# A change to a kernel

A Trainium2 kernel in raw Bass. Each change is traced through the code before it is run; then its result is given, and at the end why.

## The inputs

From the reference program:

~~~python
D_MODEL = 1024
BATCH = 1
SEQ = 256
DEPTH = 1
N_MOD = 6
EPS = 1e-6
GM_CHUNK = 128
GM_HEAD = 128
GM_GROUPS = D_MODEL // GM_HEAD
GM_WIDTH = GM_GROUPS * GM_HEAD
SSM_INNER = 2 * D_MODEL
SSM_HEAD_DIM = 64
SSM_HEADS = SSM_INNER // SSM_HEAD_DIM
SSM_GROUPS = 8
SSM_STATE = 128
SSM_CONV = 4
SSM_CHUNK = 128
CONV_DIM = SSM_INNER + 2 * SSM_GROUPS * SSM_STATE
D_FF = 4 * D_MODEL
IN_SIZES = (GM_WIDTH, GM_WIDTH, SSM_INNER, CONV_DIM, SSM_HEADS, D_MODEL, D_MODEL)
IN_WIDTH = sum(IN_SIZES)
DEPTH_2 = 2
N_MIXERS = 3
D_FF_2 = 2816
LN_EPS = 1e-5
DEEPNORM_ALPHA = (2 * DEPTH_2) ** 0.25
DEEPNORM_BETA = (8 * DEPTH_2) ** -0.25
A_HEADS = 8
A_HEAD_DIM = D_MODEL // A_HEADS
MOBA_BLOCK = 256
MOBA_TOPK = 3
MOBA_Q_CHUNK = 32
REL_BUCKETS = 32
REL_MAX_EXACT = REL_BUCKETS // 2
REL_MAX_DIST = 128
POOL_WINDOWS = (2, 4, 8, 16)
POOL_GROUP = D_MODEL // len(POOL_WINDOWS)
C_HEADS = 4
C_HEAD_DIM = D_MODEL // C_HEADS
C_CONV = 4
C_CHUNK = 64
_drawn_inputs = setup_inputs
def setup_inputs(seed=0):
    out = dict(first_inputs(seed))
    for name, value in second_inputs(seed + 1).items():
        if name != "x":
            out[name + "_2"] = value
    return out
def setup_inputs(seed=0):
    import zlib
    import numpy as np
    out = dict(_drawn_inputs(seed))
    spreads = {}
    factors = {'b_mod': 3.4,
     'gm_norm_w': 22.004,
     'gm_bs': 4.761,
     'conv_b': 8.0,
     'd_skip': 6.682,
     'ssm_norm_w': 6.571,
     'rel_bias_2': 4.799}
    for name, (base, spread) in spreads.items():
        noise = np.random.default_rng([zlib.crc32(name.encode()), seed]).standard_normal(out[name].shape)
        drawn = base * np.exp(spread * noise) if base else spread * noise
        out[name] = jnp.asarray(drawn.astype(out[name].dtype))
    for name, factor in factors.items():
        out[name] = (out[name] * factor).astype(out[name].dtype)
    return out
~~~

## The kernel

This version passes the check below. Parts that the changes do not touch are left out, as marked.

~~~python
import concourse.bass as bass
from concourse import mybir
from contextlib import ExitStack
F32 = mybir.dt.float32
F32R = mybir.dt.float32r
ACT = mybir.ActivationFunctionType
ALU = mybir.AluOpType
AX = mybir.AxisListType
P = 128
T = 256
TT = T // P
D = 1024
KD = D // P
# ... lines 14 to 19 left out
LN_EPS = 1e-5
# ... lines 21 to 82 left out
COUNTED = {
    "activated": ("relu2", "glu"),
    "operand": ("relu2", "glu"),
# ... lines 86 to 90 left out
def before(sem, stage):
    mixed = 4 if sem == "operand" else 0
# ... lines 93 to 100 left out
    for stage, g, p in DENSE:
# ... lines 102 to 129 left out
def two_blocks(nc, panels, x_in, c_in, cols_in, heads_in, ws_in, bs_in, wdt_in, rel_in, onehot_in, inv_in,
               skew, out):
    ctx = ExitStack()
    with ctx:
# ... lines 134 to 141 left out
        part = sb("part", [P, 2, T])
# ... lines 143 to 226 left out
        banks = ctx.enter_context(nc.psum_tensor("banks", [P, 2 * BANKS, CHUNK], F32))
# ... lines 228 to 237 left out
        vec_step = sem("vec_step")
        S = {n: sem(n) for n in (
            "x_loaded params_loaded c_loaded late_loaded consts_ready c_silu c_zero "
            "v_folded x_folded rel_hi rel_split v_log mod_used mod_summed mod_rowed mod_turned mod_taken ws_loaded dt_got silu_done mix_sum "
            "norm_whole stat_log mean_sum x_early squares stat_sums stat_var stat_root stat_mean norm_part norm_centred norm_y norm_hi norm_lo norm_x "
            "ident_r_ready "
            "sgu_vn sgu_vt sgu_vcopy sgu_mix sgu_y sgu_hi sgu_lo ws_masked "
            "wdt_hi wdt_lo dt_raw dt_y dt_exp dt_one dt_ln dt_ea dt_a pick_set bs_clear bs_rounded bs_split y_log cum_done cum_got cum_hi cum_lo "
            "cb_done cb_copied xt_done xdt_done row_done exp_done never_set m_done y_done y_skip "
            "y_gated y_sq y_sums y_var y_root y_f y_hi y_lo "
# ... lines 248 to 254 stand in the diff
        ev8 = ev[:, :, :, :].rearrange("p a b t -> p (a b) t")
        def mod_bank(j):
            k = MOD_ORDER.index(j)
            return MOD_AT[k % 2 if k < 4 else 0]
        def decay(n):
            flat = ev[:, :, :, :].rearrange("p a b t -> p (a b t)")
            return flat[:, n % 2 * 6 * P:(n % 2 + 1) * 6 * P]
        def mod_rows(j):
            k = MOD_ORDER.index(j)
            if k == len(MOD_ORDER) - 1:
                return part[:, :, :].rearrange("p a t -> p (a t)")
# ... lines 266 to 268 left out
        def stat_bank(stage):
            if stage in ("x", "v"):
                return {"x": 4, "v": 7}[stage]
            return BANKS * ((FIRST_GROUP[INDEX[stage] + 1] - 1) % 2)
# ... lines 273 to 324 left out
        def run(eng, s, split, take_up):
            kb, n, kind = STAGES[s][1:4]
            if kb == 8:
                def body(g, u, turn):
                    split(*ahead(s, g, u, turn, 0))
# ... lines 330 to 332 left out
                    elif last:
                        split(*ahead(s, g, u, turn, 1), halves=(0,))
                        take_up(s, g, (FIRST_GROUP[s] + u) % 2)
                        split(*ahead(s, g, u, turn, 1), halves=(1,))
                    else:
                        split(*ahead(s, g, u, turn, 1))
# ... lines 339 to 341 left out
            for q in range(FIRST_PANEL[s], FIRST_PANEL[s + 1]):
# ... lines 343 to 345 left out
                if a < PANELS and not alone:
                    split(a, a % RAW, a % SPLIT, raw_turn(a), halves=(0,) if last else (0, 1))
# ... lines 348 to 350 left out
                if a < PANELS and last and not alone:
                    split(a, a % RAW, a % SPLIT, raw_turn(a), halves=(1,))
        def split_after(split, stage_name, half):
            q = FIRST_PANEL[INDEX[stage_name] + 1] - 1 + SPLIT
            if q < PANELS:
                split(q, *raw_place(q), halves=(half,))
        @block.sync
        def _(sp):
            sp.dma_start(c_f[:, :], c_in).then_inc(S["c_loaded"], 16)
            sp.dma_start(rel[0:32, :], rel_in).then_inc(S["rel_loaded"], 16)
            sp.dma_start(onehot[:, :], onehot_in).then_inc(S["rel_loaded"], 16)
            sp.dma_start(cols[:, :], cols_in).then_inc(S["params_loaded"], 16)
            sp.dma_start(xb, x_in).then_inc(S["x_loaded"], 16)
            for r in range(RAW):
                sp.dma_start(raw[:, r, :], panels[r]).then_inc(loaded[r], 16)
            for q in range(RAW, len(PLAN) + RAW):
                name, g, p = PLAN[q - RAW]
                if name == "mod" and MOD_ORDER.index(g) < ROWS:
                    sp.wait_ge(S["mod_used"], 2 * MOD_ORDER.index(g) + p + 1)
                elif name == "mod":
                    sp.wait_ge(S["mod_summed"], 2 * (MOD_ORDER.index(g) - ROWS) + p + 1)
                else:
                    sp.wait_ge(panel_lo, 2 * (AT[name, g, p] + 1))
                sp.dma_start(raw[:, q % RAW, :], panels[q]).then_inc(loaded[q % RAW], 16)
            def refill(n, r):
                sp.wait_ge(panel_lo, 2 * (RAW * n + r - RAW - MODS + 1))
                sp.dma_start(raw[:, r, :], panels[RAW * n + r]).then_inc(loaded[r], 16)
            whole = PANELS + MODS
            with sp.Fori(len(PLAN) // RAW + 1, whole // RAW) as n:
                for r in range(RAW):
                    refill(n, r)
# ... lines 382 to 388 stand in the diff
        @block.gpsimd
        def _(pool):
            pool.memset(c_r[:, :, :], 0.0).then_inc(S["c_zero"], 1)
            pool.memset(ident[:, :], 0.0).then_inc(S["consts_ready"], 1)
            pool.memset(ones[:, :], 1.0).then_inc(S["consts_ready"], 1)
            pool.memset(mean_w[:, :], 1.0 / D).then_inc(S["consts_ready"], 1)
            pool.memset(gmean_w[:, :], 1.0 / T).then_inc(S["consts_ready"], 1)
            pool.memset(tri[:, :], 1.0).then_inc(S["consts_ready"], 1)
            pool.wait_ge(S["consts_ready"], 5)
            pool.affine_select(out=ident[:, :], in_=ident[:, :], compare_op=ALU.not_equal, fill=1.0,
                               base=0, pattern=[[-1, P]], channel_multiplier=1).then_inc(S["consts_ready"], 1)
# ... lines 400 to 420 left out
            pool.tensor_tensor(bs_r[32:33, :], bs[32:33, :], bs_r[32:33, :], ALU.subtract).then_inc(S["bs_split"], 1)
            pool.wait_ge(S["bs_split"], 1)
            pool.wait_ge(S["squares"], 2 * KD)
            pool.tensor_tensor(sq[:, 0:4, :], sq[:, 0:4, :], sq[:, 4:8, :], ALU.add).then_inc(S["v_folded"], 1)
            pool.wait_ge(S["v_folded"], 1)
            pool.tensor_tensor(sq[:, 0:2, :], sq[:, 0:2, :], sq[:, 2:4, :], ALU.add).then_inc(S["v_folded"], 1)
# ... lines 427 to 429 left out
            def y_lo(g):
                two = slice(2 * g, 2 * g + 2)
                pool.wait_ge(S["y_hi"], g + 1)
                pool.tensor_tensor(YB[:, two, 1, :], xbc[:, two, :], YB[:, two, 0, :], ALU.subtract)\
# ... lines 434 to 453 left out
            def add_first_group(n):
# ... lines 455 to 457 left out
                pool.wait_ge(S["squares"], KD * n + BANKS)
                pool.wait_ge(S["stat_sums"], n)
                total = part[:, :, :]
                for b in range(1, 5):
                    if b > 1:
                        pool.wait_ge(S["norm_part"], done + b - 1)
                    if b >= BANKS:
                        pool.wait_ge(S["squares"], KD * n + b + 1)
                    pool.tensor_tensor(total, XS[:, 0, :, :] if b == 1 else total, XS[:, b, :, :], ALU.add)\
                        .then_inc(S["norm_part"], 1)
            pool.wait_ge(half_used, 2 * FIRST_PANEL[INDEX["ff1"]])
            pool.dma_start(inv[:, :, :], inv_in).then_inc(S["inv_loaded"], 16)
            add_first_group(3)
            for i in range(6):
                if NORMED[i + 2] in SUMMED_AHEAD:
                    add_first_group(4 + i)
                if NORMED[i + 2] == "down2":
                    pool.wait_ge(half_used, 2 * FIRST_PANEL[INDEX["pool_in"]])
                    pool.memset(pu[:, :, 0:PAD], 0.0).then_inc(S["pads_clear"], 1)
                    pool.memset(pw[:, :, 0:PAD], 0.0).then_inc(S["pads_clear"], 1)
                if i < 5:
                    pool.wait_ge(S["norm_lo"], KD * (4 + i))
                for m in range(KD if i < 5 else 0):
# ... lines 481 to 486 stand in the diff
                         blocks=range(BANKS)):
                def product(b, c):
                    acc = banks[:, BANKS * group_u + b, 0:T]
                    at = c * CHUNK + b * P
                    kk = k + c - chunks[0]
                    if ready is not None and b == 0:
                        ready(kk + 1)
                    pe.matmul(acc, w_lo[:, panel_slot, at:at + P], operand[:, kk, 0, :],
                              start=starts and c == chunks[0], stop=False)
                    pe.matmul(acc, w_hi[:, panel_slot, at:at + P], operand[:, kk, 1, :], start=False, stop=False)
                    return pe.matmul(acc, w_hi[:, panel_slot, at:at + P], operand[:, kk, 0, :],
                                     start=False, stop=stops and c == chunks[-1])
                def whole_block(c):
# ... lines 500 to 502 left out
                    for acc, at in accs:
                        pe.matmul(acc, w_lo[:, panel_slot, at:at + P], operand[:, kk, 0, :],
                                  start=starts and c == chunks[0], stop=False)
                        pe.matmul(acc, w_hi[:, panel_slot, at:at + P], operand[:, kk, 0, :], start=False, stop=False)
                    ready(kk + 1)
                    for acc, at in accs:
                        last = pe.matmul(acc, w_hi[:, panel_slot, at:at + P], operand[:, kk, 1, :], start=False,
                                         stop=stops and c == chunks[-1])
                    return last
                if each is not None:
                    pe.wait_ge(panel_lo, 2 * q + 1)
                    for b in blocks:
                        for c in range(4):
# ... lines 516 to 520 left out
                            elif c == 3:
# ... lines 522 to 540 left out
            def stage_k8(name, operand, ready=None, rounded=None):
                s = INDEX[name]
                def body(g, u, turn):
                    for p in range(2):
# ... lines 545 to 547 left out
                        if name == "pool_in" and g == 1 and p == 1:
                            products((FIRST_GROUP[s] + u) % 2, FIRST_PANEL[s] + 3, split_slot(s, u, p), operand, 4, False, True,
                                     each=S["pool_block"], blocks=POOL_BLOCKS)
                            continue
                        products((FIRST_GROUP[s] + u) % 2, FIRST_PANEL[s] + 2 * g + p, split_slot(s, u, p), operand, 4 * p,
# ... lines 553 to 568 left out
            def operand_of(name, blocks):
                return lambda k: pe.wait_ge(operand_lo, before("operand", INDEX[name]) + -(-k // blocks))
            def stage_long(name, operand, kb, ready):
                s = INDEX[name]
                for q in range(panels_of(STAGES[s])):
# ... lines 574 to 576 left out
                    for g, chunks in parts.items():
# ... lines 578 to 582 left out
                        products((FIRST_GROUP[s] + g) % 2, FIRST_PANEL[s] + q, (FIRST_PANEL[s] + q) % SPLIT, operand, k,
                                 k == 0, k + len(chunks) == kb, chunks=chunks,
                                 each=bank_done if k + len(chunks) == kb and by_bank(s, g) else None)
            def plan_half(q, half, operand, ready=None):
# ... lines 587 to 589 left out
                for h, bank in enumerate(PLAN_BANKS[stage, g]):
# ... lines 591 to 593 left out
                    for b in (2 * h, 2 * h + 1):
                        acc = banks[:, bank, b % 2 * T:b % 2 * T + T]
                        for c in (2 * half, 2 * half + 1):
# ... lines 597 to 600 left out
                            pe.matmul(acc, w_lo[:, q % SPLIT, at:at + P], operand[:, k, 0, :],
                                      start=p == 0 and c == 0 and b % 2 == 0, stop=False)
                            pe.matmul(acc, w_hi[:, q % SPLIT, at:at + P], operand[:, k, 1, :], start=False, stop=False)
                            last = pe.matmul(acc, w_hi[:, q % SPLIT, at:at + P], operand[:, k, 0, :], start=False,
# ... lines 605 to 629 left out
            def stats(n, mean, stage=None):
                b = stat_bank(stage)
                if stage in NORMED:
# ... lines 633 to 635 left out
                    def whole(at, i, start):
                        pe.wait_ge(S["norm_whole"], k + 1)
                        return pe.matmul(at, mean_w[:, :], part[:, i, :], start=start, stop=i == 0 and not start)
                    pe.wait_ge(bank_x, (BANKS - 1) * (k + 1))
                    if mean:
                        if not late:
                            whole(mean_at, 0, True)
                        pe.matmul(mean_at, mean_w[:, :], xb[:, KD - 2, :], start=late, stop=False)
                        pe.wait_ge(taken, FIRST_GROUP[INDEX[stage] + 1])
                        last = pe.matmul(mean_at, mean_w[:, :], xb[:, KD - 1, :], start=False, stop=not late)
                        if not late:
                            last.then_inc(S["mean_sum"], 1)
                    if not late:
                        whole(square_at, 1, True)
                    pe.wait_ge(S["squares"], KD * n + KD - 1)
                    pe.matmul(square_at, mean_w[:, :], sq[:, KD - 2, :], start=late, stop=False)
                    if late:
                        whole(mean_at, 0, False).then_inc(S["mean_sum"], 1)
                        whole(square_at, 1, False)
                    pe.wait_ge(S["squares"], KD * (n + 1))
# ... lines 656 to 664 left out
            def busy_border(stage):
                k, bank = NORMED.index(stage) + 1, stat_bank(stage) + 3
# ... lines 667 to 671 left out
                pe.wait_ge(S["norm_y"], KD * k + 1)
# ... lines 673 to 958 left out
            for n in range(2):
                pe.wait_ge(panel_lo, 2 * POOLED + n + 1)
                pe.wait_ge(taken, FIRST_GROUP[s] - 1 + n)
                pe.wait_ge(S["pool_lo"], n + 1)
                for b in POOL_BLOCKS if n else range(BANKS):
                    m = BANKS * (1 - n) + b
                    if n and b == 0:
                        pe.wait_ge(S["pool_lo"], 3)
# ... lines 967 to 975 left out
            def pool_ready(k):
# ... lines 977 to 979 left out
                else:
                    pe.wait_ge(S["pool_y_lo"], (BANKS - 1) * n + b + 1)
# ... lines 982 to 987 left out
        def _(act):
            def split(q, r, sl, turn, behind=None, halves=(0, 1)):
                for half in halves:
                    if half == 0:
                        act.wait_ge(loaded[r], 16 * turn + 16)
                    need(act, half_used, 2 * (q - SPLIT if behind is None else behind) + half + 1)
                    w = slice(half * PANEL // 2, (half + 1) * PANEL // 2)
                    act.activation(w_hi[:, sl, w], raw[:, r, w], ACT.Copy).then_inc(panel_hi, 1)
            def square(s, g, b):
# ... lines 997 to 1000 left out
                act.activation(sq[:, BANKS * g + b, :], xb[:, BANKS * g + b, :], ACT.Square).then_inc(S["squares"], 1)
# ... lines 1002 to 1005 left out
            def stage(name, post):
                run(act, INDEX[name], split, post)
            def nothing(s, g, G):
                pass
            def round_into(dest, blocks=BANKS):
                view = dest[:, :, 0, :].rearrange("p (g b) t -> p g b t", b=blocks)
                def post(s, g, G):
                    act.wait_ge(taken, FIRST_GROUP[s] + g + 1)
                    act.activation(view[:, g, :, :], ev[:, G, 0:blocks, :], ACT.Copy).then_inc(operand_hi, 1)
                return post
            def glu_post(s, g, G):
                need(act, operand_lo, before("operand", s) + g - 1)
# ... lines 1018 to 1020 left out
            def relu2_post(s, g, G):
                need(act, operand_lo, before("operand", s) + g - 1)
# ... lines 1023 to 1025 left out
            def squares_post(s, g, G):
                if by_bank(s, g):
                    act.preload_act_table_set("natural_log_exp_and_others")
                    for b in range(BANKS):
                        if b == BANKS - 1 and STAGES[s][0] in SUMMED_AHEAD:
                            split_after(split, STAGES[s][0], 0)
                        square(s, g, b)
                    return
                act.wait_ge(taken, FIRST_GROUP[s] + g + 1)
                act.activation(by_group(sq)[:, g, :, :], by_group(xb)[:, g, :, :], ACT.Square)\
                    .then_inc(S["squares"], BANKS)
            act.wait_ge(S["tiny_set"], 1)
            def load_table(func):
                act.activation(tiny[:, 1:2], tiny[:, 0:1], func).then_inc(act_step, 1)
            def root(n):
# ... lines 1041 to 1050 stand in the diff
                act.activation(st[:, 1, :], st[:, 1, :], ACT.Ln).then_inc(S["stat_log"], 1)
                act.wait_ge(S["stat_log"], n - 1)
                act.activation(st[:, 2, :], st[:, 1, :], ACT.Exp, scale=-0.5).then_inc(S["stat_root"], 1)
            def norm_rounded(k, src, bias, stage_name):
                for m in range(KD):
                    act.wait_ge(S["norm_y"], KD * k + m + 1)
                    if bias is None:
                        ins = act.activation(H[:, m, 0, :], src[:, m, :], ACT.Copy)
                    else:
                        ins = act.activation(H[:, m, 0, :], src[:, m, :], ACT.Identity, bias=bias[:, m:m + 1])
                    ins.then_inc(S["norm_hi"], 1)
                    if m == 3:
                        split_after(split, stage_name, 1)
# ... lines 1064 to 1067 left out
            for h in range(0, HEADS, 2):
                act.wait_ge(S["rev_done"], h + 1)
                act.activation(rev[:, h, :], banks[:, 1, :], ACT.Copy).then_inc(S["rev_copied"], 1)
            act.wait_ge(S["x_loaded"], 16)
            for half in range(2):
                act.activation(by_group(sq)[:, half, :, :], by_group(xb)[:, half, :, :], ACT.Square)\
                    .then_inc(S["squares"], BANKS)
# ... lines 1075 to 1077 left out
            act.activation(ident_r[:, :], ident[:, :], ACT.Copy).then_inc(S["ident_r_ready"], 1)
            act.wait_ge(S["late_loaded"], 32)
            act.activation(wdt_r[:, :, 0, :], wdt[:, :, :], ACT.Copy).then_inc(S["wdt_hi"], 1)
            def split_half(q, half):
                split(q, *raw_place(q), halves=(half,))
            def x_rounded(blocks):
                for m in blocks:
                    act.wait_ge(S["norm_y"], m + 1)
                    act.activation(H[:, m, 0, :], ev8[:, m, :], ACT.Identity, bias=mod[:, m:m + 1])\
# ... lines 1087 to 1101 left out
            def evict(dest, func, stage, g, h, scale=1.0):
                bank_ready(stage, g, h)
                at = BANKS * g + 2 * h
                act.activation(dest[:, at:at + 2, :].rearrange("p b t -> p (b t)"), banks[:, PLAN_BANKS[stage, g][h], :],
                               func, scale=scale).then_inc(half_taken[stage], 1)
            def v_squares(g, h):
                act.wait_ge(half_taken["v"], taken_count("v", g, h))
                at = BANKS * g + 2 * h
                act.activation(sq[:, at:at + 2, :], v_t[:, at:at + 2, :], ACT.Square).then_inc(S["squares"], 2)
            def first_taps(g, h):
# ... lines 1112 to 1114 left out
                for b in (2 * h, 2 * h + 1):
                    m = BANKS * g + b
                    w, c0 = COLS["conv_w"] + CONV * m + CONV - 1, COLS["conv_b"] + m
                    act.activation(ev[:, n % 2, b, :], banks[:, PLAN_BANKS["xbc", g][h], b % 2 * T:b % 2 * T + T],
                                   ACT.Identity, bias=cols[:, c0:c0 + 1], scale=cols[:, w:w + 1])\
# ... lines 1120 to 1126 left out
            def copy_turned(j):
                act.wait_ge(S["sgu_vt"], j + 1)
                act.activation(v_nat[:, 2 * j:2 * j + 2, :, :].rearrange("p m t d -> p (m t d)"),
                               banks[:, 5 + j % 3, :], ACT.Copy).then_inc(S["sgu_vcopy"], 1)
            def sgu_rounded(j):
                act.wait_ge(S["sgu_y"], j + 1)
                act.activation(YA[:, 2 * j:2 * j + 2, 0, :], u_t[:, 2 * j:2 * j + 2, :], ACT.Copy).then_inc(S["sgu_hi"], 1)
# ... lines 1134 to 1146 left out
            for q in range(AT["u", 0, 0], FILL):
# ... lines 1148 to 1155 left out
                if after == ("z", 2, 1):
                    act.wait_ge(S["cum_done"], 1)
                    act.activation(cum_r[:, :], banks[0:64, 6, 0:3 * P], ACT.Copy).then_inc(S["cum_hi"], 1)
# ... lines 1159 to 1187 left out
            def cb_copy(g):
# ... lines 1189 to 1191 left out
                act.activation(cb[:, g % 2, :], banks[:, 3, 0:3 * P], ACT.Copy).then_inc(S["cb_copied"], 1)
            def decays(n):
# ... lines 1194 to 1196 left out
                for r in range(2):
                    h = 2 * n + r
                    for t, (at, size) in enumerate(((0, T), (T, P))):
                        act.activation(decay(n)[:, 3 * P * r + at:3 * P * r + at + size],
                                       banks[:, 5 + r, at:at + size], ACT.Exp,
                                       bias=dtv[:, 4, t, h:h + 1]).then_inc(S["exp_done"], 1)
# ... lines 1203 to 1216 left out
            def y_hi(g):
                act.wait_ge(S["y_f"], 2 * (g + 1))
                act.activation(YB[:, 2 * g:2 * g + 2, 0, :], xbc[:, 2 * g:2 * g + 2, :], ACT.Copy).then_inc(S["y_hi"], 1)
# ... lines 1220 to 1243 left out
            for q in range(AT["branch_ssm", 0, 0], len(DENSE)):
# ... lines 1245 to 1248 left out
                for half in range(2):
                    if p == 3:
                        view = MX[:, BANKS * g + 2 * half:BANKS * g + 2 * half + 2, 0, :]
                        act.wait_ge(S["mix_sum"], 2 * g + half + 1)
                        act.activation(view, ev8[:, BANKS * g + 2 * half:BANKS * g + 2 * half + 2, :], ACT.Copy, scale=0.5)\
                            .then_inc(operand_hi, 1)
                if n == 1:
                    y_roots(7, 1)
                if n < 4:
                    y_hi(4 + n)
            stage("out", squares_post)
            border_root(2, False, "out")
            norm_rounded(1, ev8, mod[:, 24:32], "out")
            stage("ff1", relu2_post)
            stage("ff2", squares_post)
            border_root(3, False, "ff2")
# ... lines 1265 to 1276 stand in the diff
                norms[0] += 1
            def feed_forward(i, last=False):
                load_table(ACT.Silu)
                stage(f"gu{i}", glu_post)
                stage(f"down{i}", squares_post)
                layer_norm(f"down{i}", last)
            feed_forward(0)
            stage("qk", nothing)
            def exps(h):
                act.wait_ge(S["s_max"], h + 1)
                pr = probs[:, h % 4, :]
                act.activation(pr[:, 0:P], pr[:, 0:P], ACT.Exp, bias=sm[:, h, 2:3], accum_out=sm[:, h, 4:5])\
                    .then_inc(S["p_exp"], 1)
                act.activation(pr[:, P:3 * P], pr[:, P:3 * P], ACT.Exp, bias=sm[:, h, 3:4], accum_out=sm[:, h, 5:6])\
                    .then_inc(S["p_exp"], 1)
            def probs_turned(h):
# ... lines 1293 to 1295 left out
                act.activation(probs_t[:, h % 4, :], banks[:, NEAR + 2, 0:3 * P], ACT.Copy).then_inc(S["pt_copied"], 1)
            def head_rounded(h):
                act.wait_ge(S["o_done"], h + 1)
                act.activation(AO[:, h, 0, :], banks[:, head_bank(h), 0:T], ACT.Copy).then_inc(S["o_hi"], 1)
            for i in range(14):
                q, half = att_half(i)
                split(q + SPLIT, *raw_place(q + SPLIT), halves=(half,))
                for h in HEADS_SCORED.get(i - 1, ()):
                    exps(h)
                if i in (3, 7):
                    for t in range(TT):
                        act.activation(v_tok[:, t, i // 4 * CHUNK:i // 4 * CHUNK + CHUNK], banks[:, value_bank(i // 4, t), :],
                                       ACT.Copy).then_inc(S["v_copied"], 1)
# ... lines 1309 to 1312 left out
            for b in range(BANKS):
# ... lines 1314 to 1317 left out
                act.activation(sq[:, b, :], xb[:, b, :], ACT.Square).then_inc(S["squares"], 1)
# ... lines 1319 to 1322 left out
            def split_ahead(p, halves=(0, 1)):
                q = FIRST_PANEL[INDEX["pool_in"]] + p
                split(q, *raw_place(q), halves=halves)
            def pool_kept():
                s = INDEX["pool_in"]
                products_done(s, 0)
                act.activation(pu[:, BANKS:KD, PAD:], group_banks(FIRST_GROUP[s] % 2), ACT.Copy).then_inc(taken, 1)
            def pool_pair_kept(w):
                s = INDEX["pool_in"]
                if w:
                    act.wait_ge(S["pool_block"], 2)
# ... lines 1334 to 1336 left out
                act.activation(pu[:, 2 * w:2 * w + 2, PAD:], banks[:, bank:bank + 2, 0:T], ACT.Copy)\
                    .then_inc(S["pool_kept"] if w else taken, 1)
            def pool_rounded(n):
                b = (slice(BANKS, KD), slice(2, 4), slice(0, 2))[n]
                act.wait_ge(S["pool_f"], n + 1)
                act.activation(PG[:, b, 0, :], pooled[:, b, :], ACT.Copy).then_inc(S["pool_hi"], 1)
            def pool_scaled(n):
                act.wait_ge(half_used, 2 * POOLED + n + 1)
                for b in range(BANKS):
                    at = COLS["pool_scale"] + BANKS * (1 - n) + b
                    act.activation(H[:, BANKS * n + b, 0, :], banks[:, pool_bank(n, b), 0:T], ACT.Copy,
                                   scale=cols[:, at:at + 1]).then_inc(S["pool_y_hi"], 1)
            split_ahead(2)
            split_ahead(3, (0,))
            pool_kept()
# ... lines 1352 to 1368 left out
        def _(vec):
# ... lines 1370 to 1377 left out
            def split(q, r, sl, turn, behind=None, halves=(0, 1)):
                for half in halves:
                    w = slice(half * PANEL // 2, (half + 1) * PANEL // 2)
                    vec.wait_ge(panel_hi, 2 * q + half + 1)
                    vec.tensor_tensor(w_lo[:, sl, w], raw[:, r, w], w_hi[:, sl, w], ALU.subtract).then_inc(panel_lo, 1)
            def split_half(q, half):
                split(q, *raw_place(q), halves=(half,))
# ... lines 1385 to 1395 left out
            def stage(name, post):
                def take_up(s, g, G):
                    post(s, g, G)
                run(vec, INDEX[name], split, take_up)
            def nothing(s, g, G):
                pass
            def keep_post(dest):
                def post(s, g, G):
                    products_done(s, g)
                    vec.tensor_copy(by_group(dest[:, :, :])[:, g, :, :], group_banks(G)).then_inc(taken, 1)
                return post
            def lo_into(dest, blocks=BANKS):
                view = dest.rearrange("p (g b) a t -> p g b a t", b=blocks)
                def post(s, g, G):
                    vec.wait_ge(operand_hi, before("operand", s) + g + 1)
                    vec.tensor_tensor(view[:, g, :, 1, :], ev[:, G, 0:blocks, :], view[:, g, :, 0, :], ALU.subtract)\
# ... lines 1412 to 1423 left out
            def deep_x(m, e):
                return vec.scalar_tensor_tensor(xb[:, m, :], xb[:, m, :], ALPHA, e, ALU.mult, ALU.add)
            def gated_x(col):
                def new_x(m, e):
                    return vec.scalar_tensor_tensor(xb[:, m, :], e, mod[:, col + m:col + m + 1], xb[:, m, :],
                                                    ALU.mult, ALU.add)
                return new_x
            def add_block(name, m):
                k = NORMED.index(name)
                vec.wait_ge(S["squares"], KD * (k + 2) + m + 1)
                if m == 1:
                    vec.wait_ge(S["stat_sums"], k + 2)
                ins = vec.tensor_tensor(part[:, :, :], XS[:, 0, :, :] if m == 1 else part[:, :, :], XS[:, m, :, :], ALU.add)
# ... lines 1437 to 1450 left out
            def split_but_last(name):
                def split_some(q, *place, halves=(0, 1)):
                    split(q, *place, halves=(0,) if q == FIRST_PANEL[INDEX[name] + 1] else halves)
                return split_some
            def stage_x(name, new_x, biased=0):
                def take_up(s, g, G):
                    if biased:
                        vec.wait_ge(S["norm_x"], KD * biased)
                    if by_bank(s, g):
                        last_group(name, g, G, new_x)
                        if name in SUMMED_AHEAD:
                            split_after(split, name, 0)
                        else:
                            split_half(FIRST_PANEL[s + 1], 1)
                        return
                    products_done(s, g)
                    for b in range(BANKS):
                        last = new_x(BANKS * g + b, banks[:, BANKS * G + b, 0:T])
                    last.then_inc(taken, 1)
                    if name not in SUMMED_AHEAD:
                        for m in (1, 2, 3):
                            add_block(name, m)
                run(vec, INDEX[name], split if name in SUMMED_AHEAD else split_but_last(name), take_up)
# ... lines 1474 to 1482 stand in the diff
                if mean:
                    step(vec.scalar_tensor_tensor(st[:, 1, :], banks[:, b + 1, 0:T], eps, st[:, 3, :], ALU.add, ALU.subtract))
                    vec.tensor_scalar(st[:, 1, :], st[:, 1, :], eps, None, ALU.max).then_inc(S["stat_var"], 1)
                elif stage in NORMED:
                    vec.tensor_scalar(st[:, 1, :], banks[:, b + 1, 0:T], eps, None, ALU.add).then_inc(S["stat_var"], 1)
                else:
                    vec.tensor_scalar(st[:, 1, :], banks[:, b, T:2 * T], eps, None, ALU.add).then_inc(S["stat_var"], 1)
            def inverse_root(n):
                vec.wait_ge(S["stat_root"], n + 1)
# ... lines 1492 to 1498 stand in the diff
                def lo(m):
                    vec.wait_ge(S["norm_hi"], KD * k + m + 1)
                    if bias is None:
                        ins = vec.tensor_tensor(H[:, m, 1, :], dest[:, m, :], H[:, m, 0, :], ALU.subtract)
                    else:
                        ins = vec.scalar_tensor_tensor(H[:, m, 1, :], dest[:, m, :], bias[:, m:m + 1], H[:, m, 0, :],
                                                       ALU.add, ALU.subtract)
                    ins.then_inc(S["norm_lo"], 1)
                if mean:
                    centred(stage_name, 1)
                    centred(stage_name, 2)
                vec.wait_ge(S["stat_root"], k + 2)
                for m in range(KD + 1):
                    if m == 5 or m == 3 and stage_name not in SUMMED_AHEAD:
# ... lines 1513 to 1524 stand in the diff
            def mod_sums(j, p):
                q, k = PLAN.index(("mod", j, p)), MOD_ORDER.index(j)
                if p == 0 and k >= 4:
                    vec.wait_ge(S["mod_turned"], k - 3)
                vec.wait_ge(loaded[q % RAW], 16 * (q // RAW) + 16)
                to = mod_rows(j)
                for c in range(4):
                    weights, by = raw[:, q % RAW, c * CHUNK:c * CHUNK + CHUNK], c_r[:, 4 * p + c, 0:1]
                    if c == 0 and p == 0:
                        step(vec.tensor_scalar(to, weights, by, None, ALU.mult))
                    elif c < 3:
                        step(vec.scalar_tensor_tensor(to, weights, by, to, ALU.mult, ALU.add))
                    else:
                        vec.scalar_tensor_tensor(to, weights, by, to, ALU.mult, ALU.add).then_inc(S["mod_summed"], 1)
                vec.wait_ge(S["mod_summed"], 2 * (k - ROWS) + p + 1)
            def mod_column(j):
                at = 4 * j
                to, bias = mod[:, at:at + 4], cols[:, COLS["b_mod"] + at:COLS["b_mod"] + at + 4]
                vec.wait_ge(S["mod_turned"], MOD_ORDER.index(j) + 1)
                if j in (2, 3, 8, 9):
                    ins = vec.scalar_tensor_tensor(to, banks[:, mod_bank(j), 0:4], 1.0, bias, ALU.add, ALU.add)
                else:
                    ins = vec.tensor_tensor(to, banks[:, mod_bank(j), 0:4], bias, ALU.add)
                ins.then_inc(S["mod_taken"], 1)
            def x_scaled(m):
                vec.scalar_tensor_tensor(ev8[:, m, :], xb[:, m, :], mod[:, KD + m:KD + m + 1], st[:, 2, :], ALU.mult,
                                         ALU.mult).then_inc(S["norm_y"], 1)
            def x_rest(b):
                vec.wait_ge(S["norm_hi"], b + 1)
                vec.scalar_tensor_tensor(H[:, b, 1, :], ev8[:, b, :], mod[:, b:b + 1], H[:, b, 0, :], ALU.add,
                                         ALU.subtract).then_inc(S["norm_lo"], 1)
# ... lines 1556 to 1567 left out
            vec.tensor_tensor(rel_r[:, 1, :], rel[:, :], rel_r[:, 0, :], ALU.subtract).then_inc(S["rel_split"], 1)
# ... lines 1569 to 1571 left out
            vec.wait_ge(S["squares"], KD)
            step(vec.tensor_tensor(sq[:, 0:4, :], sq[:, 0:4, :], sq[:, 4:8, :], ALU.add))
            vec.tensor_tensor(sq[:, 0:2, :], sq[:, 0:2, :], sq[:, 2:4, :], ALU.add).then_inc(S["x_folded"], 1)
            vec.wait_ge(S["params_loaded"], 16)
            mod_rowed(2)
            variance(0, False, EPS, "x")
# ... lines 1578 to 1593 left out
            vec.tensor_scalar(never[:, :], tri[:, :], -1.0, -MASKED, ALU.add, ALU.mult).then_inc(S["never_set"], 1)
            vec.tensor_tensor(pick_r[:, :], ident[0:64, 0:32], ident[0:64, 32:64], ALU.add).then_inc(S["pick_set"], 1)
            vec.wait_ge(S["wdt_hi"], 1)
            vec.tensor_tensor(wdt_r[:, :, 1, :], wdt[:, :, :], wdt_r[:, :, 0, :], ALU.subtract).then_inc(S["wdt_lo"], 1)
# ... lines 1598 to 1610 left out
            def dt_argument():
# ... lines 1612 to 1614 left out
                step(vec.tensor_tensor(y_v, raw_dt[:, :, 0, :], scratch, ALU.add))
                step(vec.tensor_tensor(y_v, y_v, heads[:, 0, :].unsqueeze(1).to_broadcast([P, TT, 32]), ALU.add))
# ... lines 1617 to 1619 left out
            def dt_plus_one():
                vec.wait_ge(S["dt_exp"], 1)
                vec.tensor_scalar(scratch, scratch, 1.0, None, ALU.add).then_inc(S["dt_one"], 1)
            def dt_and_a():
                vec.wait_ge(S["dt_ln"], 1)
                step(vec.scalar_tensor_tensor(dt_v, y_v, 0.0, scratch, ALU.max, ALU.add))
# ... lines 1626 to 1628 left out
            def running_sums():
# ... lines 1630 to 1633 left out
                vec.tensor_tensor(cum_r[32:64, :], banks[32:64, 6, 0:3 * P], cum_r[32:64, :], ALU.subtract)\
# ... lines 1635 to 1646 left out
            def sgu_rest(j):
                two = slice(2 * j, 2 * j + 2)
                vec.wait_ge(S["sgu_hi"], j + 1)
                vec.tensor_tensor(YA[:, two, 1, :], u_t[:, two, :], YA[:, two, 0, :], ALU.subtract).then_inc(S["sgu_lo"], 1)
            def other_taps(g, h):
                n = GROUP_ORDER["xbc"].index(g)
                bank = PLAN_BANKS["xbc", g][h]
                for tap in range(CONV - 2, -1, -1):
# ... lines 1655 to 1659 left out
                    for b in (2 * h, 2 * h + 1):
                        w = COLS["conv_w"] + CONV * (BANKS * g + b) + tap
                        last = vec.scalar_tensor_tensor(ev[:, n % 2, b, back:T], banks[:, bank, b % 2 * T:b % 2 * T + T - back],
                                                        cols[:, w:w + 1], ev[:, n % 2, b, back:T], ALU.mult, ALU.add)
                    last.then_inc(S["conv_tap"] if tap else half_taken["xbc"], 1)
            turned = 4
            for q in range(AT["u", 0, 0], FILL):
# ... lines 1667 to 1686 left out
                if after == ("u", 1, 0):
                    variance(1, False, EPS, "v")
# ... lines 1689 to 1712 left out
            def skip(m):
                at = COLS["d_skip"] + m
                vec.wait_ge(S["y_done"], m + 1)
                vec.scalar_tensor_tensor(xbc[:, m, :], xbc[:, m, :], cols[:, at:at + 1], banks[:, 7, 0:T],
                                         ALU.mult, ALU.add).then_inc(S["y_skip"], 1)
            def y_variance(g):
# ... lines 1719 to 1721 left out
                vec.tensor_scalar(st[:, g % 4, :], banks[:, 3, 0:T], EPS, None, ALU.add).then_inc(S["y_var"], 1)
# ... lines 1723 to 1735 left out
            def gate_times(g, h):
# ... lines 1737 to 1739 left out
                vec.scalar_tensor_tensor(gate_a[:, two, :], gate_a[:, two, :], 1.0, half_banks("branch_gm", g, h),
                                         ALU.add, ALU.mult).then_inc(half_taken["branch_gm"], 1)
            def mixed(g, h):
# ... lines 1743 to 1745 left out
                vec.scalar_tensor_tensor(ev8[:, two, :], gate_b[:, two, :], 1.0, half_banks("branch_ssm", g, h),
                                         ALU.add, ALU.mult).then_inc(half_taken["branch_ssm"], 1)
                vec.wait_ge(half_taken["branch_ssm"], 2 * g + h + 1)
                vec.tensor_tensor(ev8[:, two, :], ev8[:, two, :], gate_a[:, two, :], ALU.add).then_inc(S["mix_sum"], 1)
            def mixed_rest(g, h):
                two = slice(BANKS * g + 2 * h, BANKS * g + 2 * h + 2)
                vec.wait_ge(operand_hi, 2 * g + h + 1)
                vec.scalar_tensor_tensor(MX[:, two, 1, :], ev8[:, two, :], 0.5, MX[:, two, 0, :], ALU.mult, ALU.subtract)\
# ... lines 1754 to 1786 left out
                    for half in range(2):
                        split_half(q + SPLIT, half)
                        mixed_rest(g, half)
            stage_x("out", gated_x(16))
            variance(2, False, EPS, "out")
            apply_norm(1, ev8, mod[:, 32:40], mod[:, 24:32], "out")
            stage("ff1", relu2_post)
            stage_x("ff2", gated_x(40))
            variance(3, False, EPS, "ff2")
            apply_norm(2, xb, cols[:, COLS["final"]:COLS["final"] + KD], None, "ff2")
            norms = [3]
# ... lines 1798 to 1804 stand in the diff
            def feed_forward(i, ln, last=False):
                stage(f"gu{i}", glu_post)
                stage_x(f"down{i}", deep_x, norms[0] - 3)
                layer_norm(f"down{i}", ln, last)
            feed_forward(0, 0)
            stage("qk", keep_post(qk))
            vec.wait_ge(S["near_loaded"], 16 * HEADS)
            def biased_scores(h):
                vec.wait_ge(S["s_done"], h + 1)
                if h >= 4:
                    vec.wait_ge(S["pt_done"], h - 3)
                b, pr = banks[:, score_bank(h), :], probs[:, h % 4, :]
                vec.scalar_tensor_tensor(pr[:, 0:P], b[:, 0:P], SCALE, near[:, h, P:T], ALU.mult, ALU.add)\
                    .then_inc(S["s_biased"], 1)
                vec.scalar_tensor_tensor(pr[:, P:3 * P], b[:, P:3 * P], SCALE, near[:, h, :], ALU.mult, ALU.add)\
# ... lines 1820 to 1831 left out
            def head_rest(h):
                vec.wait_ge(S["o_hi"], h + 1)
                vec.tensor_tensor(AO[:, h, 1, :], banks[:, head_bank(h), 0:T], AO[:, h, 0, :], ALU.subtract)\
                    .then_inc(S["o_lo"], 1)
            for i in range(12):
                q, half = att_half(i)
                split(q + SPLIT, *raw_place(q + SPLIT), halves=(half,))
# ... lines 1839 to 1844 left out
            vec.wait_ge(S["norm_x"], KD * (norms[0] - 3))
# ... lines 1846 to 1854 left out
            def split_ahead(p, halves=(0, 1)):
                q = FIRST_PANEL[INDEX["pool_in"]] + p
                split(q, *raw_place(q), halves=halves)
            def doubled(w, first, last):
# ... lines 1859 to 1864 left out
                step(vec.tensor_tensor(here[:, :, PAD:], there[:, :, PAD:], there[:, :, PAD - reach:PAD + T - reach], ALU.add))
            def pool_means(*pairs):
                edge = max(WINDOWS)
                vec.wait_ge(S["inv_loaded"], 16)
                for w in pairs:
# ... lines 1870 to 1872 left out
                    step(vec.scalar_tensor_tensor(pooled[:, b, edge:T], sums[:, :, edge:T], 1.0 / WINDOWS[w],
                                                  pu[:, b, PAD + edge:], ALU.mult, ALU.subtract))
                b = slice(2 * pairs[0], 2 * pairs[-1] + 2)
                vec.tensor_tensor(pooled[:, b, 0:edge], pooled[:, b, 0:edge], pu[:, b, PAD:PAD + edge], ALU.subtract)\
                    .then_inc(S["pool_f"], 1)
            def pool_rest(n):
                b = (slice(BANKS, KD), slice(2, 4), slice(0, 2))[n]
                vec.wait_ge(S["pool_hi"], n + 1)
                vec.tensor_tensor(PG[:, b, 1, :], pooled[:, b, :], PG[:, b, 0, :], ALU.subtract).then_inc(S["pool_lo"], 1)
            def pool_scaled(n):
                for b in range(BANKS):
                    at = COLS["pool_scale"] + BANKS * (1 - n) + b
                    vec.wait_ge(S["pool_y_hi"], BANKS * n + b + 1)
                    vec.scalar_tensor_tensor(H[:, BANKS * n + b, 1, :], banks[:, pool_bank(n, b), 0:T], cols[:, at:at + 1],
                                             H[:, BANKS * n + b, 0, :], ALU.mult, ALU.subtract)\
                        .then_inc(taken if b == BANKS - 1 else S["pool_y_lo"], 1)
# ... lines 1889 to 1891 left out
            vec.wait_ge(S["pads_clear"], 2)
# ... lines 1893 to 1900 left out
            vec.wait_ge(S["pool_kept"], 1)
# ... lines 1902 to 1915 left out
            stage_x("pool_out", deep_x, norms[0] - 3)
            layer_norm("pool_out", 4)
            feed_forward(3, 5, last=True)
def kernel(**inputs):
# ... lines 1920 to 1930 left out
    u, v, z, xbc, dt, ga, gb = np.split(w_in, np.cumsum([D, D, 2 * D, 4 * D, SSM_HEADS, D])[:], axis=1)
# ... lines 1932 to 1987 left out
~~~

## The check

Each version is built for the chip and then run in the instruction-level simulator with its race detector on. The run must end, and the outputs must be finite and agree with the reference within bounds. A version can fail by a data race, a semaphore race, a deadlock, NaN or inf, wrong values, a read of memory that it has not written, or a refusal by the build. The simulator fills memory that was never written with NaN and refuses most reads of bytes that still belong to an earlier tile.

## Change 1, to the kernel above

~~~diff
--- before.py
+++ after.py
@@ -248,7 +248,7 @@
             "rel_loaded rel_masked rev_done rev_copied rev_other rev_stored near_loaded "
             "conv_first conv_tap tiny_set v_copied s_done s_biased s_max p_exp p_norm "
             "pt_done pt_copied o_done o_hi o_lo "
-            "pool_hi pool_lo pool_f pads_clear pool_block pool_kept pool_y_hi pool_y_lo inv_loaded x_stored").split()}
+            "pool_hi pool_lo pool_f pads_clear pool_block pool_kept pool_y_hi pool_y_lo inv_loaded x_stored mean_kept far_centred out_far").split()}
         block = ctx.enter_context(nc.Block())
         xb = XS[:, :, 0, :]
         sq = XS[:, :, 1, :]
@@ -382,7 +382,10 @@
             for q in range(whole // RAW * RAW, whole):
                 refill(q // RAW, q % RAW)
             for g in range(4):
-                sp.wait_ge(S["norm_x"], KD * 5 + 2 * (g + 1))
+                if g < 3:
+                    sp.wait_ge(S["norm_x"], KD * 5 + 2 * (g + 1))
+                else:
+                    sp.wait_ge(S["out_far"], 2)
                 two = slice(2 * g, 2 * g + 2)
                 sp.dma_start(out[:, two, :], xb[:, two, :]).then_inc(S["x_stored"], 16)
             sp.wait_ge(S["x_stored"], 64)
@@ -481,6 +484,11 @@
                     at = COLS["ln_b"] + KD * i + m
                     pool.tensor_scalar(xb[:, m, :], xb[:, m, :], cols[:, at:at + 1], None, ALU.add)\
                         .then_inc(S["norm_x"], 1)
+            pool.wait_ge(S["mean_kept"], 1)
+            pool.wait_ge(S["mean_sum"], 6)
+            pool.wait_ge(S["squares"], KD * 10)
+            for m in range(3, KD):
+                pool.tensor_tensor(xb[:, m, :], xb[:, m, :], part[:, 0, :], ALU.subtract).then_inc(S["far_centred"], 1)
         @block.tensor
         def _(pe):
             def products(group_u, q, panel_slot, operand, k, starts, stops, chunks=range(4), ready=None, rounded=None, each=None,
@@ -1041,10 +1049,12 @@
                 load_table(ACT.Sqrt)
                 act.wait_ge(S["stat_var"], n + 1)
                 act.activation(st[:, 1, :], st[:, 1, :], ACT.Sqrt).then_inc(S["stat_root"], 1)
-            def border_root(n, mean, stage_name):
+            def border_root(n, mean, stage_name, last=False):
                 if mean:
                     act.wait_ge(S["mean_sum"], n - 3)
                     act.activation(st[:, 3, :], banks[:, stat_bank(stage_name), 0:T], ACT.Square).then_inc(S["stat_mean"], 1)
+                if last:
+                    act.activation(part[:, 0, :], banks[:, stat_bank(stage_name), 0:T], ACT.Copy).then_inc(S["mean_kept"], 1)
                 if stage_name not in SUMMED_AHEAD:
                     split_after(split, stage_name, 0)
                 act.wait_ge(S["stat_var"], n + 1)
@@ -1265,12 +1275,12 @@
             norm_rounded(2, xb, None, "ff2")
             norms = [3]
             def layer_norm(stage_name, last=False):
-                border_root(norms[0] + 1, True, stage_name)
+                border_root(norms[0] + 1, True, stage_name, last)
                 at = COLS["ln_b"] + KD * (norms[0] - 3)
                 if not last:
                     norm_rounded(norms[0], xb, cols[:, at:at + KD], stage_name)
                 else:
-                    for m in range(KD):
+                    for m in range(KD - 2):
                         act.wait_ge(S["norm_y"], KD * norms[0] + m + 1)
                         act.activation(xb[:, m, :], xb[:, m, :], ACT.Identity, bias=cols[:, at + m:at + m + 1])\
                             .then_inc(S["norm_x"], 1)
@@ -1474,9 +1484,11 @@
             def centred(stage, m):
                 vec.tensor_tensor(xb[:, m, :], xb[:, m, :], banks[:, stat_bank(stage), 0:T], ALU.subtract)\
                     .then_inc(S["norm_centred"], 1)
-            def variance(n, mean, eps, stage=None):
+            def variance(n, mean, eps, stage=None, last=False):
                 if mean:
                     vec.wait_ge(S["stat_mean"], n - 3)
+                    if last:
+                        vec.wait_ge(S["mean_kept"], 1)
                     centred(stage, 0)
                 vec.wait_ge(S["stat_sums"], n + 1)
                 b = stat_bank(stage)
@@ -1492,7 +1504,9 @@
                 step(vec.reciprocal(st[:, 2, :], st[:, 1, :]))
             def apply_norm(k, dest, scale, bias, stage_name, mean=False, operand=True):
                 def scaled(m):
-                    if mean:
+                    if mean and not operand and m >= 3:
+                        vec.wait_ge(S["far_centred"], m - 2)
+                    elif mean:
                         vec.wait_ge(S["norm_centred"], KD * (k - 3) + m + 1)
                     vec.scalar_tensor_tensor(dest[:, m, :], xb[:, m, :], scale[:, m:m + 1], st[:, 2, :], ALU.mult,
                                              ALU.mult).then_inc(S["norm_y"], 1)
@@ -1513,12 +1527,17 @@
                         split_after(split, stage_name, m // 2 - 1)
                     if m < KD:
                         scaled(m)
-                    if mean and m + 3 < KD:
+                    if mean and operand and m + 3 < KD:
                         centred(stage_name, m + 3)
                     if m == 0 and operand:
                         lo(0)
                     if m > 1 and operand:
                         lo(m - 1)
+                if not operand:
+                    for m in (KD - 2, KD - 1):
+                        vec.wait_ge(S["norm_y"], KD * k + m + 1)
+                        vec.tensor_scalar(dest[:, m, :], dest[:, m, :], bias[:, m:m + 1], None, ALU.add)\
+                            .then_inc(S["out_far"], 1)
             def mod_rowed(j):
                 vec.wait_ge(S["mod_used"], 2 * MOD_ORDER.index(j) + 2)
                 vec.tensor_copy(mod_rows(j), banks[:, mod_bank(j), :]).then_inc(S["mod_rowed"], 1)
@@ -1798,7 +1817,7 @@
             def layer_norm(stage_name, i, last=False):
                 k = norms[0]
                 at = KD * i
-                variance(k + 1, True, LN_EPS, stage_name)
+                variance(k + 1, True, LN_EPS, stage_name, last)
                 apply_norm(k, xb, cols[:, COLS["ln_g"] + at:COLS["ln_g"] + at + KD],
                            cols[:, COLS["ln_b"] + at:COLS["ln_b"] + at + KD], stage_name, True, not last)
                 norms[0] += 1
~~~

### Trace

1. Hunks in order.
- Semaphores `mean_kept`, `far_centred`, `out_far` are added.
- SP: the store of blocks 6:8 waits `out_far` >= 2 instead of `norm_x` >= 48.
- Pool: waits `mean_kept` 1, `mean_sum` 6, `squares` 80; subtracts `part[:, 0, :]` from `xb` blocks 3..7, incrementing `far_centred`.
- ACT `border_root`: in the last norm, copies bank `stat_bank` columns 0:T into `part[:, 0, :]`, incrementing `mean_kept`.
- ACT `layer_norm`: the last bias add covers blocks 0..5.
- DVE `variance`: waits `mean_kept` before `centred(stage, 0)`.
- DVE `scaled`: last norm, m >= 3 waits `far_centred` m-2.
- DVE `apply_norm`: last norm drops `centred(m+3)`, adds bias on blocks 6, 7, incrementing `out_far`.
- DVE `layer_norm` passes `last`.

2. Indices. `norms` starts at 3; `feed_forward(3, 5, last=True)` gives `ln` 5, six layer norms, so k = 8 and n = 9. `mean_sum` wait in `border_root` is n-3 = 6, equal to Pool's 6. Final `squares` count is `KD*(n+1)` = 80, equal to Pool's `KD*10`. ACT's `at` is `ln_b + 8*5`, and DVE's bias is `ln_b + KD*5`, the same columns. The constants agree.

3. Legality. Pool's new instruction reads `xb` and `part`, both SBUF, [128, 256] fp32, from partition 0; no PSUM operand. ACT copies PSUM to SBUF in fp32. `part` is read by PE matmuls; its declared dtype is `sb`'s default, left out, and Pool and DVE write it with the same kind of fp32 op in `add_first_group` and `add_block`. DVE's `tensor_scalar` with a [128,1] pointer scalar from `cols` is an ordinary form. No refusal shows.

4. ACT write to `part[:, 0, :]`: does it overwrite bytes still in use? PE's readers in the norms: `whole(mean_at, 0, ...)` reads `part[:, 0, :]`, `whole(square_at, 1, ...)` reads `part[:, 1, :]`. Not late: `whole(mean_at, 0, True)` comes before `last.then_inc(S["mean_sum"], 1)`; late: the `whole` matmul carries the increment itself. The Trainium skill, TensorE page, states that matmuls end in program order. ACT waits `mean_sum` >= 6 before the Square, and the copy follows on the same queue. Earlier writers of `part` in the norms: Pool `add_first_group` and DVE `add_block`; PE waits `norm_whole` k+1 before reading the sum, so those writes precede `mean_sum` 6 through PE. The chain from `norm_part` to `norm_whole` lies in omitted lines 1437 to 1450. `part[:, 1, :]`, possibly still being read by PE, is disjoint from half 0. The `mean_sum` wait closes it.

5. PSUM bank b = `stat_bank("down3")`. New reader: ACT copy. PE's mean writes ended at `mean_sum` 6. Omitted lines 633 to 635 define `square_at`; `variance` reads `banks[:, b + 1, 0:T]` for these stages, so the squares go to bank b+1. Could DVE read bank b together with ACT, which is a collision even read against read? `centred(stage, 0)` now waits `mean_kept` 1, and `centred` 1 and 2 come later on DVE. Previously `stat_mean` separated the two engines; now `mean_kept` does, since the copy is ACT's last access of bank b. `busy_border` uses b+3. The two ACT instructions, Square and Copy, both read b and write different tensors.

6. Pool writes `xb` blocks 3..7. Prior accessors:
- PE reads `xb[:, 6]` and `xb[:, 7]` for the mean; both precede the `mean_sum` increment in either ordering. Waited at 6.
- ACT squares read every block; `squares` >= 80 is the full count, all from ACT in order. Each square follows DVE's `new_x` write of that block by its wait (lines 997 to 1000, omitted, or `taken`).
- Pool's `add_first_group` reads `XS[:, 0..4]`, DVE's `add_block` reads `XS[:, m]` up to 5 (PE adds 6 and 7 directly). Are these reads ordered before Pool's overwrite of blocks 3, 4, 5? They feed `part`, which PE reads after `norm_whole`, before `mean_sum` 6. Each adds into `part` in a chain ending at `norm_whole`, so completion is carried through PE to Pool's wait.
- Pool's own earlier bias adds on `xb` (`norm_x`) are waited by DVE at `stage_x`, `KD*biased` = 40, before `deep_x`.
Pool's read of `part[:, 0, :]` follows `mean_kept` 1. The five subtracts touch different blocks and each core stays on its partitions, so the GpSimd warning about consecutive instructions does not bite.

7. `far_centred` runs 1..5 for m = 3..7; `scaled(m)` waits m-2: m=3 waits 1, m=5 waits 3, m=7 waits 5. One producer, each wait reachable. For m = 0..2 the wait is `norm_centred` 40+m+1 = 41..43; five earlier norms give 40, and `centred` 0, 1, 2 still run. Every block is centred exactly once. Does any other wait want `norm_centred` 48? None is printed, and no stage follows the last norm to reuse bank b; `busy_border` waits `norm_y` `KD*k+1`, unchanged.

8. The removed `centred(m+3)` calls carried no waits. `scaled` reads `st[:, 2, :]` after `stat_root` k+2 = 10, untouched.

9. DVE bias on blocks 6, 7: same-engine read after write, closed by `norm_y` >= 64+6+1 = 71 and 72; the total reaches 72. ACT no longer touches these blocks. `bias` is not None in `layer_norm`. `cols` was loaded long before, under `params_loaded`. `dest` is `xb`, so the result is scaled value plus `ln_b`, as ACT's Identity computed.

10. `norm_x` now ends at 40+6 = 46. SP waits 42, 44, 46 for g = 0..2, reachable, and `out_far` 2 for g = 3, which both DVE adds must reach. Other `norm_x` waits are `KD*biased` or, before the `att_out` writes, `KD * (norms[0] - 3)`, at most 40. Pool gives 1..40 and ACT 41..46; ACT's increments follow `norm_y` 65, which follows DVE's wait at 40, so the two producers stay ordered. `x_stored` still totals 64.

11. Cycle check. ACT copy needs `mean_sum` 6, which the Square already needed, and is issued before ACT's `stat_var` wait. DVE waits `mean_kept` before producing `stat_var`: ACT reaches the copy with no DVE dependence beyond the Square's. Pool needs `squares` 80, issued in `squares_post` before `border_root`. DVE's `scaled(3)` then waits for Pool, which waits on nothing later from DVE. No cycle forms. `mean_kept` has two waiters at 1 and one increment, which is unambiguous.

12. Values. The mean bank holds the token mean on all partitions, as `mean_w` is uniform [P, P]; the fp32 copy keeps it, and Pool's fp32 subtract equals `centred`. The copy writes all of `part[:, 0, :]` before Pool reads it.

13. Weighing. No fault was followed to a failure. The riskiest new accesses are Pool's overwrite of `xb` blocks 3..5 against the summing reads, and ACT's overwrite of `part[:, 0, :]`; both are closed by the `mean_sum` >= 6 waits through PE's `norm_whole` wait, with the PSUM read pair closed by `vec.wait_ge(S["mean_kept"], 1)`. Residual risk sits in the omitted `add_block` and `last_group` lines. The forecast is a pass.

Verdict before the run: it passes the check (chance of passing: 80 in 100).

### Result

The version passed the check.

## Why change 1 passed

A near version failed with a data race:

~~~text
PsumBankConflict: PSUM bank conflict (core 0): DVE READ(banks) and the earlier Activation READ(banks) both use PSUM bank 4, partitions 0-31, and nothing orders them: the earlier instruction is Activation instruction #977 and engine DVE is only synchronized with Activation instructions through #976.
Prior Instruction I-12659 : ACT Activation out=[dt.float32@part_set:[[512, 128], [1, 256]]] in=[dt.float32@banks_set+2048:[[4096, 128], [1, 256]], 0, 1, 0] func=ActivationFunctionType.Copy  update:S[mean_kept]++1
[cut]
~~~

From that version to this one:

~~~diff
--- before.py
+++ after.py
@@ -1485,7 +1485,9 @@
                 vec.tensor_tensor(xb[:, m, :], xb[:, m, :], banks[:, stat_bank(stage), 0:T], ALU.subtract)\
                     .then_inc(S["norm_centred"], 1)
-            def variance(n, mean, eps, stage=None):
+            def variance(n, mean, eps, stage=None, last=False):
                 if mean:
                     vec.wait_ge(S["stat_mean"], n - 3)
+                    if last:
+                        vec.wait_ge(S["mean_kept"], 1)
                     centred(stage, 0)
                 vec.wait_ge(S["stat_sums"], n + 1)
@@ -1816,5 +1818,5 @@
                 k = norms[0]
                 at = KD * i
-                variance(k + 1, True, LN_EPS, stage_name)
+                variance(k + 1, True, LN_EPS, stage_name, last)
                 apply_norm(k, xb, cols[:, COLS["ln_g"] + at:COLS["ln_g"] + at + KD],
                            cols[:, COLS["ln_b"] + at:COLS["ln_b"] + at + KD], stage_name, True, not last)
~~~

The exposed place is the PSUM bank `stat_bank(stage_name)` that holds the last norm's mean. In the kernel before the change, ACT read it once, in the Square that increments `stat_mean`, and `vec.wait_ge(S["stat_mean"], n - 3)` kept DVE's `centred` reads behind it. The change adds a second ACT read after the Square, the Copy into `part[:, 0, :]`, which `stat_mean` does not cover.

The rule is in the Trainium skill, PSUM page: two engines on one bank and quadrant collide, read against read included. `vec.wait_ge(S["mean_kept"], 1)` before `centred(stage, 0)` keeps it right, and the call `variance(k + 1, True, LN_EPS, stage_name, last)` switches that wait on. `centred` 1 and 2 are issued later on DVE.

The near version lacks both lines. Its message names I-12659, the Copy with `S[mean_kept]++1`, reading `banks_set+2048`: 2048 / 512 is bank 4. DVE is synchronized through #976, one short of the Copy at #977, which fits the Square directly before it. The DVE side is cut; it is likely `centred(stage, 0)`. Message and skill page agree.

Pool's subtracts on `xb` wait for `mean_kept` 1, `mean_sum` 6 and `squares` 80. The version was not run on a chip.

The trace in hindsight. Step 5 decided it: it identified the read-against-read bank pair and closed it with the `mean_kept` wait. The counts recompute: k = 8, n = 9, `squares` 80, `norm_centred` 41..43, `norm_y` 71 and 72, `norm_x` 46.

Several steps rested on left-out lines: step 3 (dtype of `part`), steps 4 and 6 (chain to `norm_whole`, the waits in `square`, how far `add_block` runs), step 5 (`square_at`, `busy_border`), step 7 (other `norm_centred` waits) and step 10 (whether the left-out lines hold other `norm_x` waits; Pool's 40 increments are printed). The pass settles those doubts for the simulator only. The trace named no second fault.

To carry over. When a change adds a further PSUM read on one engine after the instruction whose semaphore another engine waits on, check that the other engine's next access to that bank and quadrant waits on the new last read, even when both only read.
